# Transformer blocks with attention, PEER experts, gated recurrence and feed-forward layers

A Trainium2 kernel in raw Bass, and a series of changes to it. Each change is traced through the code, then its result is given.

The sync engine streams 245 weight chunks through the two slots of `raw`. The scalar engine copies each chunk into the four-slot ring `wh`, and the vector engine subtracts to leave the remainder in `wl`. The tensor engine forms each product with a streamed chunk by three matmuls over high and low parts and writes `ub`, `acc` or `mb` in PSUM, which the scalar and vector engines evacuate. Every hand-over is a counting semaphore: `raw_in`, `w_high` and `w_low` for weights, `c_done` for finished chunks, `u_free` for released `ub` units, and further families for attention, the expert gates `G` and the feed-forward stages. Inside the vector engine, `link` makes a step wait for its own completion through `dve`.

## The inputs

The reference program's inputs, by name, type and shape:

~~~text
x: float32 [1, 256, 1024]
norm1_w: float32 [1, 1024]
w_in: float32 [1, 1024, 6656]
b_gate: float32 [1, 2048]
diff_lq1: float32 [1, 64]
diff_lk1: float32 [1, 64]
diff_lq2: float32 [1, 64]
diff_lk2: float32 [1, 64]
diff_subln_w: float32 [1, 128]
chunk_rel_bias: float32 [1, 8, 257]
w_branch_diff: float32 [1, 1024, 1024]
w_branch_chunk: float32 [1, 512, 1024]
w_out: float32 [1, 1024, 1024]
norm2_w: float32 [1, 1024]
peer_wq: float32 [1, 1024, 1024]
peer_keys: float32 [1, 8, 2, 128, 64]
peer_u: float32 [1, 16384, 1024]
peer_v: float32 [1, 16384, 1024]
final_norm_w: float32 [1024]
ffn1_pre_g_2: float32 [1, 1024]
ffn1_w_gu_2: float32 [1, 1024, 5632]
ffn1_w_down_2: float32 [1, 2816, 1024]
ffn1_post_g_2: float32 [1, 1024]
mix_pre_g_2: float32 [1, 1024]
w_in_2: float32 [1, 1024, 1792]
conv_w_2: float32 [1, 4, 512]
conv_b_2: float32 [1, 512]
w_rg_2: float32 [1, 8, 64, 64]
b_rg_2: float32 [1, 512]
w_ig_2: float32 [1, 8, 64, 64]
b_ig_2: float32 [1, 512]
lru_lambda_2: float32 [1, 512]
sinks_2: float32 [1, 8]
g_lru_out_2: float32 [1, 512]
g_attn_out_2: float32 [1, 512]
w_o_2: float32 [1, 1024, 1024]
mix_post_g_2: float32 [1, 1024]
ffn2_pre_g_2: float32 [1, 1024]
ffn2_w_gu_2: float32 [1, 1024, 5632]
ffn2_w_down_2: float32 [1, 2816, 1024]
ffn2_post_g_2: float32 [1, 1024]
~~~

## The kernel

This version passes the check below. Parts that the changes do not touch are left out, as marked.

~~~python
import numpy as np
import concourse.bass as bass
import concourse.mybir as mybir
from contextlib import ExitStack
F32 = mybir.dt.float32
F32R = mybir.dt.float32r
I32 = mybir.dt.int32
U32 = mybir.dt.uint32
ALU = mybir.AluOpType
ACT = mybir.ActivationFunctionType
AX = mybir.AxisListType
P = 128
T = 256
TT = T // P
D = 1024
KD = D // P
EPS = 1e-6
HEADS = 8
SUB = 64
PEER_H, NKEY, TOPK = 8, 128, 16
D_FF = 2816
FT = D_FF // P
LT = 4
CONV = 4
MASKED = -1e30
LAM_INIT = 0.8 - 0.6
CW = 2048
RAW = 2
RING = 4
AHEAD = RING - 1
_sizes = [("qk", 12), ("vd", 4), ("vc", 2), ("gate", 8), ("bd", 4), ("bc", 2), ("out", 4),
          ("wq", 4), ("peer", 128), ("gu1", 22), ("dn1", 11), ("in2", 7), ("wo", 4),
          ("gu2", 22), ("dn2", 11)]
CH = {}
NCH = 0
for _name, _n in _sizes:
    CH[_name] = NCH
    NCH += _n
_usizes = [("qk", 12), ("gate", 8), ("bd", 4), ("bc", 4), ("wq", 4), ("gu1", 22),
           ("in2", 7), ("gu2", 22)]
UN = {}
_n0 = 0
for _name, _n in _usizes:
    UN[_name] = _n0
    _n0 += _n
QG = 4
QW = NKEY // QG
GT = 8
GROUPS = T // GT
NORMS = ["norm1_w", "norm2_w", "final_norm_w", "ffn1_pre_g_2", "ffn1_post_g_2", "mix_pre_g_2",
         "g_attn", "mix_post_g_2", "ffn2_pre_g_2", "ffn2_post_g_2"]
def build_program(nc, A, out):
    ctx = ExitStack()
    with ctx:
        def sem(name):
            return ctx.enter_context(nc.semaphore(name))
        def sb(name, shape, dt=F32, at=ctx):
            return at.enter_context(nc.sbuf_tensor(name, shape, dt))
        raw = sb("raw", [P, RAW, CW])
        wh = sb("wh", [P, RING, CW], F32R)
        wl = sb("wl", [P, RING, CW], F32R)
        resid = sb("resid", [P, TT, D])
        xh = sb("xh", [P, KD, T], F32R)
        xl = sb("xl", [P, KD, T], F32R)
# ... lines 65 to 133 left out
        G = sb("G", [P, 2, QW, T], at=st)
# ... lines 135 to 186 left out
        acc = ctx.enter_context(nc.psum_tensor("acc", [P, 4, 512], F32))
        ub = ctx.enter_context(nc.psum_tensor("ub", [P, 2, 512], F32))
        mb = ctx.enter_context(nc.psum_tensor("mb", [P, 2, 512], F32))
# ... lines 190 to 200 left out
        wb_used = sem("wb_used")
        x_in = sem("x_in")
        x_out = sem("x_out")
        consts = sem("consts")
        par1 = sem("par1")
# ... lines 206 to 215 left out
        at_ex = sem("at_ex")
        at_a = sem("at_a")
        at_t = sem("at_t")
        at_v = sem("at_v")
        at_o = sem("at_o")
        at_d = sem("at_d")
        lam_s = sem("lam_s")
        lam_e = sem("lam_e")
        bt_done = sem("bt_done")
        sk_ps = sem("sk_ps")
        sk_sb = sem("sk_sb")
        tk_x = sem("tk_x")
        tk_e = sem("tk_e")
        ix_in = sem("ix_in")
        ix_ps = sem("ix_ps")
        ix_sb = sem("ix_sb")
        ix_l = sem("ix_l")
        g_one1 = sem("g_one1")
        rows_go = sem("rows_go")
        g_eq = sem("g_eq")
        g_two = sem("g_two")
        g_ps = sem("g_ps")
        g_sb = sem("g_sb")
        pool_c = sem("pool_c")
        hd_g = sem("hd_g")
        hd_m = sem("hd_m")
        a_h = sem("a_h")
        a_l = sem("a_l")
        f_s = sem("f_s")
        f_f = sem("f_f")
        f_h = sem("f_h")
        f_l = sem("f_l")
        v2_sb = sem("v2_sb")
        x2_sb = sem("x2_sb")
        ls_z = sem("ls_z")
        ls_e = sem("ls_e")
        xc_ok = sem("xc_ok")
        rg_ps = sem("rg_ps")
        rg_sb = sem("rg_sb")
        la_ok = sem("la_ok")
        la_e = sem("la_e")
        m2_ok = sem("m2_ok")
        mu_ok = sem("mu_ok")
        yq_ok = sem("yq_ok")
        ss_ps = sem("ss_ps")
        yl_ok = sem("yl_ok")
        done = sem("done")
        block = ctx.enter_context(nc.Block())
        @block.sync
        def _(sp):
            stream = A["wstream"]
            for c in range(RAW):
                sp.dma_start(raw[:, c, :], stream[c]).then_inc(raw_in[c % RAW], 16)
            def load(c, slot):
                sp.wait_ge(w_low, c - RAW + 1)
                sp.dma_start(raw[:, slot, :],
                             stream[bass.ds(c, 1)].rearrange("a p n -> p (a n)")).then_inc(raw_in[slot], 16)
            pairs = (NCH - RAW) // 2
            with sp.Fori(0, pairs) as i:
                for j in range(2):
                    load(i * 2 + (RAW + j), j)
            for c in range(RAW + 2 * pairs, NCH):
                load(c, c % RAW)
            sp.wait_ge(done, 1)
            sp.dma_start(out.rearrange("(a p) d -> p a d", p=P), resid[:, :, :]).then_inc(x_out, 16)
            sp.wait_ge(x_out, 16)
        @block.gpsimd
        def _(pool):
            pool.dma_start(resid[:, :, :], A["x"].rearrange("(a p) d -> p a d", p=P)).then_inc(x_in, 16)
            def load_wb(n):
                if n >= 2:
                    pool.wait_ge(wb_used, n - 1)
                a = A[NORMS[n]]
                w = a.shape[1]
                pool.dma_start(wb[:, n % 2, 0:w], a.to_broadcast([P, w])).then_inc(wb_in[n % 2], 16)
            load_wb(0)
            load_wb(1)
            pool.memset(ident[:, :], 0.0).then_inc(pool_c, 1)
            pool.iota(iota[:, :], [[1, NKEY]], base=0, channel_multiplier=0,
                      allow_small_or_imprecise_dtypes=True).then_inc(consts, 1)
            pool.iota(ndi[:, :], [[1, T]], base=-P, channel_multiplier=-1,
                      allow_small_or_imprecise_dtypes=True).then_inc(consts, 1)
            pool.wait_ge(pool_c, 1)
            pool.affine_select(out=ident[:, :], in_=ident[:, :], compare_op=ALU.not_equal, fill=1.0,
                               base=0, pattern=[[-1, P]], channel_multiplier=1).then_inc(consts, 1)
            pool.dma_start(lq[:, :, :], A["lq"].to_broadcast([P, 4 * SUB])
                           .rearrange("p (a b) -> p a b", a=4)).then_inc(par1, 16)
            pool.dma_start(subw[:, :], A["subln"].to_broadcast([P, P])).then_inc(par1, 16)
            pool.dma_start(bgate[:, :], A["b_gate"]).then_inc(par1, 16)
            pool.dma_start(rb[:, :, :], A["rel"]).then_inc(rb_in, 16)
            pool.wait_ge(rb_in, 16)
            pool.memset(rb[0:SUB, :, T - SUB:T], MASKED).then_inc(rb_ok, 1)
            load_wb(2)
            pool.wait_ge(keys_go, 1)
            pool.dma_start(keysT[:, :, :], A["keys"]).then_inc(keys_in, 16)
            def rows(n, j):
                pool.wait_ge(g_ps, n - 1)
                pool.sem_inc(rows_go, 1)
                for k in range(GT):
                    last = pool.tensor_scalar(one1[:, j % 2, k, :], iota[:, :],
                                              i1c[:, j * GT + k:j * GT + k + 1], None, ALU.is_equal)
                last.then_inc(g_one1, 1)
            ncopy = 0
            def rows4(q, i):
                base = (q - 1) * 8 + i
                pool.wait_ge(g_one1, GROUPS + base * 4)
                pool.tensor_copy(i1c[:, :], i1T[:, bass.ds(i * (4 * GT), 4 * GT)]).then_inc(pool_c, 1)
                pool.wait_ge(pool_c, base + 2)
                for j in range(4):
                    rows(q * GROUPS + i * 4 + j, j)
            pool.wait_ge(ix_l, 2)
            for q in range(1, QG):
                with pool.Fori(0, 8) as i:
                    rows4(q, i)
            for n in range(3, 6):
                load_wb(n)
            pool.wait_ge(par2_go, 1)
            pool.memset(xin[:, :, 0:CONV - 1], 0.0).then_inc(x2_sb, 1)
            pool.memset(ones[:, :], 1.0).then_inc(x2_sb, 1)
            pool.memset(bd[:, :, :, :], 0.0).then_inc(pool_c, 1)
            pool.memset(m2[:, :], 0.0).then_inc(pool_c, 1)
            pool.dma_start(cols[:, :, :], A["cols"]).then_inc(par2, 16)
# ... lines 338 to 340 left out
            for g, name in enumerate(("w_rg", "w_ig")):
                for r in range(2):
                    pool.dma_start(bd[SUB * r:SUB * r + SUB, g, :, SUB * r:SUB * r + SUB],
                                   A[name][r]).then_inc(par2, 16)
            pool.affine_select(out=m2[:, :], in_=m2[:, :], compare_op=ALU.is_ge, fill=MASKED,
# ... lines 346 to 352 left out
        def _(act):
            def split(c, slot):
                act.wait_ge(raw_in[slot % RAW], arrived(c, slot))
                if not isinstance(c, int) or c >= RING:
                    act.wait_ge(c_done, c - RING + 1)
                act.copy(wh[:, slot, :], raw[:, slot % RAW, :]).then_inc(w_high, 1)
            def arrived(c, slot):
                return ((c - slot % RAW) // RAW) * 16 + 16 if isinstance(c, int) else \
                    (c - slot % RAW) * (16 // RAW) + 16
            def ahead(c):
                if isinstance(c, int) and c + AHEAD < NCH:
                    split(c + AHEAD, (c + AHEAD) % RING)
            def ahead_at(c, cmod):
                split(c + AHEAD, (cmod + AHEAD) % RING)
            nt = [0]
            def transposed(dh, dl, tiles, to=0):
                for g in range(tiles // 2):
                    act.wait_ge(t_ps, nt[0] + 1)
                    act.copy(dh[:, to + 2 * g:to + 2 * g + 2, :],
                             acc[:, g, :].rearrange("p (a b) -> p a b", a=2)).then_inc(t_high, 1)
                    nt[0] += 1
            def read_acc(dst, stage, banks=4):
                act.wait_ge(c_done, CH[stage] + dict(_sizes)[stage])
                for b in range(banks):
                    tt, nb = (b // 2, b % 2) if banks == 4 else (b, 0)
                    last = act.copy(dst[:, tt, nb * 512:nb * 512 + 512], acc[:, b, :])
                last.then_inc(c_read, 1)
            for c in range(AHEAD):
                split(c, c)
            transposed(xh, xl, KD)
            with act.Fori(0, 3) as i:
                for j in range(4):
                    ahead_at(i * 4 + j, j)
                    act.wait_ge(c_done, i * 4 + (j + 1))
                    act.copy(qkT[:, bass.ds(i * 8 + 2 * j, 2), :],
                             ub[:, j % 2, :].rearrange("p (a b) -> p a b", a=2)).then_inc(u_free, 1)
            for c in range(CH["vd"], CH["vd"] + 4):
                ahead(c)
            read_acc(vd, "vd")
            for c in range(CH["vc"], CH["vc"] + 2):
                ahead(c)
            read_acc(vc, "vc", banks=2)
            act.wait_ge(par1, 48)
            with act.Fori(0, 2) as i:
                for j in range(4):
                    ahead_at(i * 4 + (CH["gate"] + j), CH["gate"] + j)
                    act.wait_ge(c_done, i * 4 + (CH["gate"] + j + 1))
                    for k in range(2):
                        last = act.activation(gate[:, bass.ds(i * 8 + (2 * j + k), 1), :],
                                              ub[:, j % 2, k * T:k * T + T].rearrange("p (a b) -> p a b", a=1),
                                              ACT.Sigmoid, bias=bgate[:, bass.ds(i * 8 + (2 * j + k), 1)])
                    last.then_inc(u_free, 1)
            act.wait_ge(lam_s, 2)
            act.activation(lams[:, 2:4], lams[:, 0:2], ACT.Exp).then_inc(lam_e, 1)
            def attention(count, n0, sb_, pb_, pt_, mx_, r_, scale_of, blocks_of, nk_of, sink=None):
                def exps(n):
                    b = n % 2
                    nk = nk_of(n)
                    act.wait_ge(at_sm, n0 + n + 1)
                    for r in range(2):
                        act.activation(pb_[:, b, r, 0:nk], sb_[:, b, r, 0:nk], ACT.Exp,
                                       bias=mx_[:, b, r:r + 1], scale=scale_of(n),
                                       accum_out=r_[:, b, r:r + 1]).then_inc(at_ex, 1)
                    if sink is not None:
                        act.activation(es2[:, b, :], sd2[:, b, :], ACT.Exp).then_inc(la_e, 1)
                def turn(n):
                    b = n % 2
                    act.wait_ge(at_t, n0 + n + 1)
                    if n >= 2:
                        act.wait_ge(at_o, n0 + n - 1)
                    w = blocks_of(n)
                    act.copy(pt_[:, b, 0:w, :], ub[:, b, 0:w * P].rearrange("p (a b) -> p a b", a=w)
                             ).then_inc(at_v, 1)
# ... lines 426 to 438 left out
            for u in range(4):
                ahead(CH["wq"] + u)
                act.wait_ge(c_done, CH["wq"] + u + 1)
                act.copy(pqT[:, 2 * u:2 * u + 2, :],
                         ub[:, (UN["wq"] + u) % 2, :].rearrange("p (a b) -> p a b", a=2)).then_inc(u_free, 1)
            for n in range(4):
                tt, k = n // 2, n % 2
# ... lines 446 to 450 left out
            for tt in range(TT):
# ... lines 452 to 454 left out
                for k, dst in enumerate((i1T, i2T)):
                    act.copy(dst[:, tt * P:tt * P + P], mb[:, tt, k * P:k * P + P])
                act.copy(gTh[:, tt * P:tt * P + P].bitcast(F32R), mb[:, tt, 2 * P:3 * P]).then_inc(ix_sb, 1)
            def spread(n, b, tok, qb):
                act.wait_ge(g_ps, n + 1)
                act.copy(G[:, qb, :, tok], mb[:, b, 0:GT * QW].rearrange("p (t i) -> p i t", i=QW)
                         ).then_inc(g_sb, 1)
# ... lines 462 to 465 left out
            def iteration(q, i, first=False):
                m = i + 8 * q
                c = m * 4 + (C5 - 1)
                def gelu(k):
                    act.wait_ge(c_done, C5 + 1 if first and k == 0 else m * 4 + (C5 + 2 * k))
                    if not first:
                        act.wait_ge(a_l, m * 2 + (k - 1))
                    act.activation(hid[:, k, :, :].rearrange("p a b -> p (a b)"), ub[:, k, :], ACT.Gelu
                                   ).then_inc(hd_g, 1)
                def high(k):
                    act.wait_ge(hd_m, m * 2 + (k + 1))
                    act.copy(ah[:, k, :, :], hid[:, k, :, :]).then_inc(a_h, 1)
                def groups(a):
                    if q + 1 < QG:
                        for j in (a, a + 1):
                            spread(i * 4 + ((q + 1) * GROUPS + j), j % 2,
                                   bass.ds(i * (4 * GT) + j * GT, GT), (q + 1) % 2)
# ... lines 483 to 508 left out
            ahead(C5 + 127)
            read_acc(y_again, "peer")
            def ffn(gu, dn, nf):
                transposed(xh, xl, KD)
                C, U = CH[gu], UN[gu]
                def hidden(c, cmod, u, umod, n, b):
                    ahead_at(c, cmod)
                    act.wait_ge(c_done, c + 1)
                    if not isinstance(n, int) or n >= 2:
                        act.wait_ge(f_f, n - 1)
                    act.activation(fs[:, b, :], ub[:, umod % 2, 0:T], ACT.Silu).then_inc(f_s, 1)
                for j in range(2):
                    hidden(C + j, C + j, U + j, U + j, nf + j, j % 2)
                with act.Fori(0, 5) as i:
                    for j in range(2, 6):
                        hidden(i * 4 + (C + j), C + j, i * 4 + (U + j), U + j, i * 4 + (nf + j), j % 2)
                for c in range(CH[dn], CH[dn] + 11):
                    ahead(c)
                read_acc(y_again, dn)
            ffn("gu1", "dn1", 0)
            transposed(xh, xl, KD)
            act.wait_ge(x2_sb, 3)
            for u in range(7):
                ahead(CH["in2"] + u)
                act.wait_ge(c_done, CH["in2"] + u + 1)
                b = (UN["in2"] + u) % 2
                src = ub[:, b, :].rearrange("p (a b) -> p a b", a=2)
                if u < 2:
                    act.copy(xin[:, 2 * u:2 * u + 2, CONV - 1:], src).then_inc(u_free, 1)
                elif u < 4:
                    act.activation(gl[:, 2 * u - 4:2 * u - 2, :], src, ACT.Gelu_apprx_tanh).then_inc(u_free, 1)
                elif u < 6:
                    act.copy(q2T[:, 2 * u - 8:2 * u - 6, :], src).then_inc(u_free, 1)
                else:
                    act.copy(q2T[:, 4, :], src[:, 0, :]).then_inc(u_free, 1)
            act.copy(v2[:, :, :], mb[:, :, 0:P]).then_inc(v2_sb, 1)
            act.wait_ge(ls_z, 1)
            act.activation(lsg[:, 1, :], lsg[:, 0, :], ACT.Exp).then_inc(ls_e, 1)
            act.wait_ge(ls_z, 2)
            act.activation(lsg[:, 3, :], lsg[:, 2, :], ACT.Ln).then_inc(ls_e, 1)
            for t in range(LT):
                act.wait_ge(rg_ps, t + 1)
                act.activation(gr[:, t, :], acc[:, t, 0:T], ACT.Sigmoid, bias=cols[:, 5, t:t + 1])
                act.activation(gi[:, t, :], acc[:, t, T:2 * T], ACT.Sigmoid, bias=cols[:, 6, t:t + 1]
                               ).then_inc(rg_sb, 1)
            act.wait_ge(la_ok, 1)
            act.activation(th[:, :, :], la[:, :, :], ACT.Tanh).then_inc(la_e, 1)
            act.activation(la[:, :, :], la[:, :, :], ACT.Exp).then_inc(la_e, 1)
            attention(8, 24, s2_sb, p2_sb, p2T, smx2, rs2, lambda n: 1.0, lambda n: 2 * (1 + n % 2),
                      lambda n: P * (1 + n % 2), sink=True)
            act.wait_ge(m2_ok, 1)
            act.activation(th[:, :, :], th[:, :, :], ACT.Sqrt, scale=-1.0).then_inc(mu_ok, 1)
            transposed(xh, xl, 4, to=4)
            for c in range(CH["wo"], CH["wo"] + 4):
                ahead(c)
            read_acc(y_again, "wo")
            ffn("gu2", "dn2", 22)
        @block.vector
        def _(v):
            steps = [0]
            def link(ins):
                steps[0] += 1
                ins.then_inc(dve, 1)
                v.wait_ge(dve, steps[0])
            def low(c, slot):
                v.wait_ge(w_high, c + 1)
                v.tensor_tensor(wl[:, slot, :], raw[:, slot % RAW, :], wh[:, slot, :].bitcast(F32),
                                ALU.subtract).then_inc(w_low, 1)
            def ahead(c):
                if c + AHEAD < NCH:
                    low(c + AHEAD, (c + AHEAD) % RING)
            def ahead_at(c, cmod):
                low(c + AHEAD, (cmod + AHEAD) % RING)
            def rsqrt(dst, src, ti, ta, tb):
                link(v.tensor_scalar(ti, src.bitcast(I32), 1, None, ALU.logical_shift_right))
                link(v.tensor_scalar(dst.bitcast(I32), ti, -1.0, float(0x5F3759DF), ALU.mult, ALU.add))
                for _ in range(4):
                    link(v.tensor_tensor(ta, dst, dst, ALU.mult))
                    link(v.scalar_tensor_tensor(tb, ta, -0.5, src, ALU.mult, ALU.mult))
                    link(v.scalar_tensor_tensor(dst, tb, 1.5, dst, ALU.add, ALU.mult))
# ... lines 589 to 609 left out
            def go_transpose():
                v.engine_nop().then_inc(t_in, 1)
            def transposed(dh, dl, tiles, to=0):
                for g in range(tiles // 2):
                    v.wait_ge(t_high, nt[0] + 1)
                    v.tensor_tensor(dl[:, to + 2 * g:to + 2 * g + 2, :],
                                    acc[:, g, :].rearrange("p (a b) -> p a b", a=2),
                                    dh[:, to + 2 * g:to + 2 * g + 2, :].bitcast(F32),
                                    ALU.subtract).then_inc(t_low, 1)
                    nt[0] += 1
            for c in range(AHEAD):
                low(c, c)
            v.wait_ge(x_in, 16)
            rms(resid, y, junk[:, :])
            go_transpose()
# ... lines 625 to 664 left out
            def first_weights(n):
                b, nk = n % 2, P * (1 + n % 2)
                v.wait_ge(at_ex, 2 * n + 2)
                if n >= 2:
                    v.wait_ge(at_d, n - 1)
                if n < 16:
                    link(v.reciprocal(rr[:, b, :], rs[:, b, :]))
# ... lines 672 to 677 left out
            def first_output(n):
                b, j = n % 2, (n % 16) // 2
                v.wait_ge(at_o, n + 1)
                if n < 16:
                    v.tensor_copy(y[:, b, j * P:j * P + P], mb[:, b, 0:P]).then_inc(at_d, 1)
                else:
                    v.wait_ge(at_a, n + 1)
                    link(v.tensor_scalar(oc[:, b, j, 0:SUB], mb[:, b, 0:SUB], rr[:, b, 0:1], None, ALU.mult))
                    v.tensor_scalar(oc[:, b, j, SUB:P], mb[:, b, SUB:P], rr[:, b, 1:2], None, ALU.mult
                                    ).then_inc(at_d, 1)
            first_bias(0)
            for n in range(24):
# ... lines 690 to 694 left out
            first_output(23)
            v.wait_ge(at_d, 24)
            for tt in range(TT):
                for h in range(HEADS):
# ... lines 699 to 715 left out
            for u in range(4):
                ahead(CH["bd"] + u)
                n = UN["bd"] + u
                v.wait_ge(c_done, CH["bd"] + u + 1)
                v.tensor_tensor(mg[:, 2 * u:2 * u + 2, :], ub[:, n % 2, :].rearrange("p (a b) -> p a b", a=2),
                                gate[:, 2 * u:2 * u + 2, :], ALU.mult).then_inc(u_free, 1)
            for u in range(4):
                if u % 2 == 0:
                    ahead(CH["bc"] + u // 2)
                n = UN["bc"] + u
                v.wait_ge(c_done, CH["bc"] + u // 2 + 1)
                gslice = gate[:, 8 + 2 * u:10 + 2 * u, :]
                v.tensor_tensor(gslice, ub[:, n % 2, :].rearrange("p (a b) -> p a b", a=2),
                                gslice, ALU.mult).then_inc(u_free, 1)
                v.wait_ge(u_free, 2 + n + 1)
                m = mg[:, 2 * u:2 * u + 2, :]
                link(v.tensor_tensor(m, m, gslice, ALU.add))
# ... lines 733 to 740 left out
            def add_acc(src):
                ncd[0] += 1
                v.wait_ge(c_read, ncd[0])
                for tt in range(TT):
                    link(v.tensor_tensor(resid[:, tt, :], resid[:, tt, :], src[:, tt, :], ALU.add))
# ... lines 746 to 755 left out
                def each(items, ops):
                    for k, it in enumerate(items):
                        ins = ops(*it)
                        if k == len(items) - 1:
                            link(ins)
# ... lines 761 to 786 left out
                    link(v.tensor_tensor(work, cabf[:, s, :, :, None].to_broadcast(sq),
                                         iota[:, None, None, 0:TOPK].to_broadcast(sq), ALU.is_equal))
                    link(v.tensor_tensor(work, work, i16f[:, :, s, None, :].to_broadcast(sq), ALU.mult))
                    link(v.tensor_reduce(esel[:, s, :].rearrange("p (h k) -> p h k", h=PEER_H), work,
                                         AX.X, ALU.add))
                v.wait_ge(tk_e, tt + 1)
                link(v.tensor_reduce(gsum[:, :], gate_t[:, :, :], AX.X, ALU.add))
                link(v.reciprocal(grec[:, :], gsum[:, :]))
                v.tensor_tensor(gate_t[:, :, :], gate_t[:, :, :],
                                grec[:, :, None].to_broadcast([P, PEER_H, TOPK]), ALU.mult).then_inc(ix_in, 1)
                v.wait_ge(ix_sb, tt + 1)
                v.tensor_tensor(gTl[:, tt * P:tt * P + P].bitcast(F32R), mb[:, tt, 2 * P:3 * P],
                                gTh[:, tt * P:tt * P + P], ALU.subtract).then_inc(ix_l, 1)
            v.wait_ge(ix_l, 2)
            def second(n, b, tok, q):
                if not isinstance(n, int) or n >= 2:
                    v.wait_ge(g_ps, n - 1)
                shape = [P, GT, QW]
                v.wait_ge(g_two, n)
                v.tensor_tensor(one2[:, :, :], i2T[:, tok][:, :, None].to_broadcast(shape),
                                iota[:, None, q * QW:q * QW + QW].to_broadcast(shape), ALU.is_equal
                                ).then_inc(g_eq, 1)
                v.wait_ge(g_eq, n + 1)
                v.tensor_tensor(g2h[:, b, :, :], one2[:, :, :], gTh[:, tok][:, :, None].to_broadcast(shape),
                                ALU.mult)
                v.tensor_tensor(g2l[:, b, :, :], one2[:, :, :], gTl[:, tok][:, :, None].to_broadcast(shape),
                                ALU.mult).then_inc(g_two, 1)
            def first_rows(n, b, tok):
                shape = [P, GT, NKEY]
                v.tensor_tensor(one1[:, b, :, :], i1T[:, tok][:, :, None].to_broadcast(shape),
                                iota[:, None, :].to_broadcast(shape), ALU.is_equal).then_inc(g_one1, 1)
            for j in range(2):
                second(j, j, slice(j * GT, j * GT + GT), 0)
                first_rows(j, j, slice(j * GT, j * GT + GT))
            with v.Fori(1, GROUPS // 2) as i:
                for j in range(2):
                    tok = bass.ds(i * (2 * GT) + j * GT, GT)
                    second(i * 2 + j, j, tok, 0)
                    first_rows(i * 2 + j, j, tok)
            C5 = CH["peer"]
            def iteration(q, i, first=False):
                m = i + 8 * q
                c = m * 4 + (C5 - 1)
                def masks(a):
                    if q + 1 < QG:
                        for j in (a, a + 1):
                            second(i * 4 + ((q + 1) * GROUPS + j), j % 2,
                                   bass.ds(i * (4 * GT) + j * GT, GT), q + 1)
                def gated(k):
                    v.wait_ge(hd_g, m * 2 + (k + 1))
                    v.wait_ge(g_sb, GROUPS * (q + 1))
                    v.tensor_tensor(hid[:, k, :, :], hid[:, k, :, :],
                                    G[:, q % 2, bass.ds(i * 4 + 2 * k, 2), :], ALU.mult).then_inc(hd_m, 1)
                def lowpart(k):
                    v.wait_ge(a_h, m * 2 + (k + 1))
                    v.tensor_tensor(al[:, k, :, :], hid[:, k, :, :], ah[:, k, :, :].bitcast(F32),
                                    ALU.subtract).then_inc(a_l, 1)
# ... lines 844 to 872 left out
            def ffn(gu, dn, nf):
# ... lines 874 to 876 left out
                C, U = CH[gu], UN[gu]
                def hidden(c, cmod, umod, n, b, dst):
                    ahead_at(c, cmod)
                    v.wait_ge(f_s, n + 1)
                    if not isinstance(n, int) or n >= 2:
                        v.wait_ge(f_l, n - 1)
                    v.tensor_tensor(ff[:, b, :], fs[:, b, :], ub[:, umod % 2, T:2 * T], ALU.mult
                                    ).then_inc(f_f, 1)
                    v.wait_ge(f_f, n + 1)
                    v.tensor_copy(fh[:, dst, :], ff[:, b:b + 1, :]).then_inc(u_free, 1)
                    v.wait_ge(u_free, 2 + U - nf + n + 1)
                    v.tensor_tensor(fl[:, dst, :], ff[:, b:b + 1, :], fh[:, dst, :].bitcast(F32),
                                    ALU.subtract).then_inc(f_l, 1)
# ... lines 890 to 926 left out
            link(v.tensor_scalar(lsg[:, 3, :], lsg[:, 3, :], -8.0, None, ALU.mult))
            v.wait_ge(u_free, 2 + UN["in2"] + 2)
            for t in range(LT):
                link(v.tensor_scalar(xc[:, t, :], xin[:, t, 0:T], cols[:, 0, t:t + 1], cols[:, 4, t:t + 1],
# ... lines 931 to 944 left out
            link(v.tensor_tensor(gr[:, :, :], la[:, :, :], la[:, :, :], ALU.mult))
            v.scalar_tensor_tensor(th[:, :, :], gr[:, :, :], 1.0, th[:, :, :], ALU.add, ALU.mult
                                   ).then_inc(m2_ok, 1)
            def win_bias(n):
                b, nk, j = n % 2, P * (1 + n % 2), n // 2
                v.wait_ge(at_sc, 24 + n + 1)
                v.scalar_tensor_tensor(s2_sb[:, b, :, 0:nk], acc[:, 2 * b:2 * b + 2, 0:nk], 0.125,
                                       m2[:, None, T - nk:T].to_broadcast([P, 2, nk]),
                                       ALU.mult, ALU.add).then_inc(at_b, 1)
                v.wait_ge(at_b, 24 + n + 1)
                link(v.tensor_reduce(mx2[:, b, :], s2_sb[:, b, :, 0:nk], AX.X, ALU.max))
                link(v.tensor_tensor(mx2[:, b, :], mx2[:, b, :], sinkb[:, j, :], ALU.max))
                link(v.tensor_scalar(smx2[:, b, :], mx2[:, b, :], -1.0, None, ALU.mult))
                v.tensor_tensor(sd2[:, b, :], smx2[:, b, :], sinkb[:, j, :], ALU.add).then_inc(at_sm, 1)
            def win_weights(n):
                b = n % 2
                v.wait_ge(la_e, 2 + n + 1)
                v.wait_ge(at_ex, 2 * (24 + n) + 2)
                if n >= 2:
                    v.wait_ge(at_d, 24 + n - 1)
                link(v.tensor_tensor(rs2[:, b, :], rs2[:, b, :], es2[:, b, :], ALU.add))
                v.reciprocal(rr2[:, b, :], rs2[:, b, :]).then_inc(at_a, 1)
            def win_output(n):
                b, j = n % 2, n // 2
                v.wait_ge(at_o, 24 + n + 1)
                v.wait_ge(at_a, 24 + n + 1)
                link(v.tensor_scalar(o2[:, b, j, 0:SUB], mb[:, b, 0:SUB], rr2[:, b, 0:1], None, ALU.mult))
                v.tensor_scalar(o2[:, b, j, SUB:P], mb[:, b, SUB:P], rr2[:, b, 1:2], None, ALU.mult
                                ).then_inc(at_d, 1)
            v.wait_ge(x2_sb, 3)
            win_bias(0)
            for n in range(8):
                if n + 1 < 8:
                    win_bias(n + 1)
                win_weights(n)
                if n >= 1:
                    win_output(n - 1)
            win_output(7)
            v.wait_ge(at_d, 32)
            o2f = o2[:, :, :, :].rearrange("p a b c -> p a (b c)")
            rms(o2f, o2f, junk_again[:, 0:512], width=512)
# ... lines 986 to 990 left out
            link(ins)
            v.wait_ge(u_free, 2 + UN["in2"] + 4)
            link(v.tensor_tensor(hs[:, :, :], hs[:, :, :], gl[:, :, :], ALU.mult))
            v.tensor_tensor(gr[:, :, :], hs[:, :, :], hs[:, :, :], ALU.mult).then_inc(yq_ok, 1)
            v.wait_ge(ss_ps, 1)
            link(v.tensor_scalar(wv[:, :], ub[:, 0, 0:T], 1.0 / 512, EPS, ALU.mult, ALU.add))
            rsqrt(wr_[:, :], wv[:, :], wi_[:, :], wa_[:, :], wb_[:, :])
            for t in range(LT):
# ... lines 999 to 1015 left out
        def _(pe):
# ... lines 1017 to 1033 left out
            def three(dst, stand, move, first, last):
                (sh, sl), (mh, ml) = stand, move
                pe.matmul(dst, sh, mh, start=first, stop=False)
                pe.matmul(dst, sh, ml, start=False, stop=False)
                return pe.matmul(dst, sl, mh, start=False, stop=last)
            def unit(slot, u, ubank, kt=KD, at=0, sh=xh, sl=xl, tiles=2):
                if u is not None:
                    pe.wait_ge(u_free, u + 1)
                for t in range(tiles):
                    for k in range(kt):
                        o = at + (t * kt + k) * P
                        last = three(ub[:, ubank, t * T:t * T + T],
                                     (wh[:, slot, o:o + P], wl[:, slot, o:o + P]),
                                     (sh[:, k, :], sl[:, k, :]), k == 0, k == kt - 1)
                return last
            def unit_chunk(c, cmod, u, umod, tiles=2):
                pe.wait_ge(w_low, c + 1)
                unit(cmod % RING, u, umod % 2, tiles=tiles).then_inc(c_done, 1)
            def acc_chunk(c, cmod, sh, sl, k0, first, last, width=2):
                pe.wait_ge(w_low, c + 1)
                slot = cmod % RING
                for k in range(4 // width):
                    for tt in range(TT):
                        for nb in range(width):
                            o = (k * width + nb) * 512
                            tok = slice(tt * P, tt * P + P)
                            ins = three(acc[:, tt * width + nb, :],
                                        (sh[:, k0 + k, tok], sl[:, k0 + k, tok]),
                                        (wh[:, slot, o:o + 512], wl[:, slot, o:o + 512]),
                                        first and k == 0, last and k == 4 // width - 1)
                ins.then_inc(c_done, 1)
            transpose(y, KD)
            pe.wait_ge(t_low, nt[0])
# ... lines 1067 to 1078 left out
            def attention(count, n0, q_of, k_of, pb_, pt_, v_of, single_of):
                def scores(n):
                    b = n % 2
                    nk = P * (1 + b)
                    if n >= 2:
                        pe.wait_ge(at_b, n0 + n - 1)
                    for r in range(2):
                        rows = slice(SUB * r, SUB * r + SUB)
                        last = pe.matmul(acc[:, 2 * b + r, 0:nk], q_of(n)[rows, b * P:b * P + P],
                                         k_of(n)[rows, 0:nk], start=True, stop=True)
                    last.then_inc(at_sc, 1)
                def turn(n):
                    b = n % 2
                    pe.wait_ge(at_a, n0 + n + 1)
                    at = 0
                    for r in range(1 if single_of(n) else 2):
                        for kb in range(1 + b):
                            last = pe.transpose(ub[:, b, at:at + P], pb_[:, b, r, kb * P:kb * P + P],
                                                ident[:, :])
                            at += P
                    last.then_inc(at_t, 1)
                def output(n):
                    b = n % 2
                    pe.wait_ge(at_v, n0 + n + 1)
                    if n >= 2:
                        pe.wait_ge(at_d, n0 + n - 1)
                    parts = 1 if single_of(n) else 2
                    w = P // parts
                    for r in range(parts):
                        for kb in range(1 + b):
                            last = pe.matmul(mb[:, b, r * w:r * w + w], pt_[:, b, r * (1 + b) + kb, :],
                                             v_of(n, kb, r, w), start=kb == 0, stop=kb == b)
                    last.then_inc(at_o, 1)
# ... lines 1112 to 1119 left out
            pe.wait_ge(c_read, 2)
            pe.wait_ge(u_free, 2 + UN["bd"])
            def v1(n, kb, r, w):
                j = (n % 16) // 2
                return (vd if n < 16 else vc)[:, kb, j * P + r * w:j * P + r * w + w]
# ... lines 1125 to 1130 left out
            for u in range(4):
                pe.wait_ge(w_low, CH["bd"] + u + 1)
                n = UN["bd"] + u
                unit((CH["bd"] + u) % RING, n, n % 2, sh=odh, sl=odl).then_inc(c_done, 1)
            for c in range(CH["bc"], CH["bc"] + 2):
                pe.wait_ge(w_low, c + 1)
                for k in range(2):
                    n = UN["bc"] + 2 * (c - CH["bc"]) + k
                    last = unit(c % RING, n, n % 2, kt=4, at=k * 2 * 4 * P, sh=och, sl=ocl)
                last.then_inc(c_done, 1)
            pe.wait_ge(bt_done, 4)
            for k in range(4):
# ... lines 1143 to 1145 left out
            for u in range(4):
                unit_chunk(CH["wq"] + u, CH["wq"] + u, UN["wq"] + u, UN["wq"] + u)
            pe.wait_ge(u_free, 2 + UN["wq"] + 4)
            pe.wait_ge(keys_in, 16)
            for n in range(4):
# ... lines 1151 to 1166 left out
            def spread(n, b):
                pe.wait_ge(g_two, n + 1)
                pe.wait_ge(g_one1, n + 1)
                if not isinstance(n, int) or n >= 2:
                    pe.wait_ge(g_sb, n - 1)
                for k in range(GT):
                    dst = mb[:, b, k * QW:k * QW + QW]
                    pe.matmul(dst, one1[:, b, k, :], g2h[:, b, k, :], start=True, stop=False)
                    last = pe.matmul(dst, one1[:, b, k, :], g2l[:, b, k, :], start=False, stop=True)
                last.then_inc(g_ps, 1)
# ... lines 1177 to 1185 left out
                def groups(a):
                    if q + 1 < QG:
                        for j in (a, a + 1):
                            spread(i * 4 + ((q + 1) * GROUPS + j), j % 2)
                def values(c, cmod, k, start=False):
                    pe.wait_ge(a_l, m * 2 if k == 1 else m * 2 + 1)
                    acc_chunk(c, cmod, ah[:, k, :, :], al[:, k, :, :], 0, start, False)
                def hidden(c, cmod, k):
                    if not (first and k == 0):
                        pe.wait_ge(hd_g, m * 2 + (k - 1))
                    unit_chunk(c, cmod, None, k)
# ... lines 1197 to 1217 left out
            def ffn(gu, dn, nf):
                transpose(y_again, KD)
                pe.wait_ge(t_low, nt[0])
                C, U = CH[gu], UN[gu]
                for j in range(2):
                    unit_chunk(C + j, C + j, U + j, U + j)
                with pe.Fori(0, 5) as i:
                    for j in range(2, 6):
                        unit_chunk(i * 4 + (C + j), C + j, i * 4 + (U + j), U + j)
                pe.wait_ge(f_l, nf + FT)
                for k in range(11):
                    acc_chunk(CH[dn] + k, CH[dn] + k, fh, fl, 2 * k, k == 0, k == 10)
# ... lines 1230 to 1237 left out
            for tt in range(TT):
                for k in range(KD):
                    o = (KD + k) * P
                    tok = slice(tt * P, tt * P + P)
                    last = three(mb[:, tt, 0:P], (xh[:, k, tok], xl[:, k, tok]),
                                 (wh[:, c % RING, o:o + P], wl[:, c % RING, o:o + P]), k == 0, k == KD - 1)
            last.then_inc(c_done, 1)
            pe.wait_ge(par2, 96)
            for t in range(LT):
                pe.wait_ge(xc_ok, t + 1)
                pe.matmul(acc[:, t, 0:T], bd[:, 0, t, :], xc[:, t, :], start=True, stop=True)
                pe.matmul(acc[:, t, T:2 * T], bd[:, 1, t, :], xc[:, t, :], start=True, stop=True
                          ).then_inc(rg_ps, 1)
            pe.wait_ge(u_free, 2 + UN["in2"] + 7)
            pe.wait_ge(v2_sb, 1)
            pe.wait_ge(rg_sb, LT)
# ... lines 1254 to 1265 left out
def layout(inputs):
    n = {k: np.asarray(a) for k, a in inputs.items()}
    def tiles(w):
        k, m = w.shape
        return w.reshape(k // P, P, m // P, P).transpose(2, 1, 0, 3)
    def chunks(t):
        per = CW // (t.shape[2] * P)
        return t.reshape(t.shape[0] // per, per, P, -1).transpose(0, 2, 1, 3).reshape(-1, P, CW)
    def wide(w):
        k, m = w.shape
        per = CW // m
        return w.reshape(k // P // per, per, P, m).transpose(0, 2, 1, 3).reshape(-1, P, CW)
# ... lines 1278 to 1295 left out
    def by_pair(a, axis):
        shape = a.shape[:axis] + (2, 4, SUB) + a.shape[axis + 1:]
        return a.reshape(shape).swapaxes(axis, axis + 1).reshape(a.shape)
# ... lines 1299 to 1303 left out
    def columns(a):
        return np.ascontiguousarray(a.reshape(-1, P).T)
    rev = np.pad(n["chunk_rel_bias"][0][:, ::-1], ((0, 0), (P - 1, P - 1)), mode="edge")
    rel = np.stack([rev[:, P - 1 - q:P - 1 - q + T] for q in range(P)])
    A = {
# ... lines 1309 to 1324 left out
def kernel(**inputs):
    import concourse.bacc as _bacc
    from concourse.bass_utils import run_bass_kernel_spmd as _run
    arrays = layout(inputs)
    nc = _bacc.Bacc("TRN2", target_bir_lowering=False, num_devices=1)
    A = {k: nc.dram_tensor(f"in_{k}", a.shape, mybir.dt.from_np(a.dtype), kind="ExternalInput").ap()
         for k, a in arrays.items()}
    out = nc.dram_tensor("out_x", (T, D), F32, kind="ExternalOutput").ap()
    build_program(nc, A, out)
    r = _run(nc, [{f"in_{k}": a for k, a in arrays.items()}], core_ids=[0])
    return r.results[0]["out_x"].reshape(1, T, D)
~~~

## The check

Each version is built for the chip and then run in the instruction-level simulator with its race detector on. The run must end, and the outputs must be finite and agree with the reference within bounds. A version can fail by a data race (a PSUM bank conflict among them), a semaphore race, a deadlock, NaN or inf, wrong values, a read of memory that it has not written, or a refusal by the build. The simulator fills memory that was never written with NaN and refuses most reads of bytes that still belong to an earlier tile.

## Change 1, to the kernel above

~~~diff
--- before.py
+++ after.py
@@ -380,7 +380,12 @@
             for c in range(AHEAD):
                 split(c, c)
             transposed(xh, xl, KD)
-            with act.Fori(0, 3) as i:
+            for j in range(4):
+                ahead(j)
+                act.wait_ge(c_done, j + 1)
+                act.copy(qkT[:, 2 * j:2 * j + 2, :],
+                         ub[:, j % 2, :].rearrange("p (a b) -> p a b", a=2)).then_inc(u_free, 1)
+            with act.Fori(1, 3) as i:
                 for j in range(4):
                     ahead_at(i * 4 + j, j)
                     act.wait_ge(c_done, i * 4 + (j + 1))
@@ -802,7 +807,8 @@
                 if not isinstance(n, int) or n >= 2:
                     v.wait_ge(g_ps, n - 1)
                 shape = [P, GT, QW]
-                v.wait_ge(g_two, n)
+                if not isinstance(n, int) or n >= 1:
+                    v.wait_ge(g_two, n)
                 v.tensor_tensor(one2[:, :, :], i2T[:, tok][:, :, None].to_broadcast(shape),
                                 iota[:, None, q * QW:q * QW + QW].to_broadcast(shape), ALU.is_equal
                                 ).then_inc(g_eq, 1)
~~~

The first four turns of the scalar engine's `qkT` copy loop are written out with plain integers ahead of a shorter `Fori(1, 3)`, and `second` skips its `g_two` wait when `n` is 0. Two things are to be checked: whether the peeled `ahead(j)` calls keep the slots and the `raw_in` and `c_done` thresholds of the loop, and whether `one2` has no pending reader when `second` first writes it.

`ahead(j)` gets plain integers and calls `split` for c = 3, 4, 5, 6 with slots 3, 0, 1, 2. At i = 0 the loop's `ahead_at(i * 4 + j, j)` gave the same c and `(cmod + AHEAD) % RING`. The integer arm of `arrived` gives 32, 48, 48, 64; the loop arm, `(c - slot % RAW) * (16 // RAW) + 16`, gives the same four. On `c_done` the loop waited for 0, 1, 2, 3; the integer form drops only the 0, for slot 3, which `split(c, c)` over c = 0 to 2 had not filled. Each copy waits for `j + 1`, and the four together fill `qkT` tiles 0 to 7. `Fori(1, 3)` continues with chunks 4 to 11, so twelve `u_free` increments remain.

`second` writes `one2` first, and its two products read it. `second(j, j, ...)` with j = 0 is the first call, and a wait for `g_two` to reach 0 passes at any count, so skipping it releases nothing. n = 1 satisfies `n >= 1`, and loop expressions are not `int`; both keep the wait.

Verdict: it passes the check.

Result: the version passed the check.

## Change 2, to the kernel above

~~~diff
--- before.py
+++ after.py
@@ -36,7 +36,7 @@
 for _name, _n in _sizes:
     CH[_name] = NCH
     NCH += _n
-_usizes = [("qk", 12), ("gate", 8), ("bd", 4), ("bc", 4), ("wq", 4), ("gu1", 22),
+_usizes = [("qk", 12), ("gate", 8), ("bd", 4), ("bc", 4), ("wq", 4), ("peer", 64), ("gu1", 22),
            ("in2", 7), ("gu2", 22)]
 UN = {}
 _n0 = 0
~~~

The table `_usizes` gains a `peer` entry of 64 units between `wq` and `gu1`, which moves the `UN` offsets of `gu1`, `in2` and `gu2` up by 64. Two things are to be checked: whether `u_free` receives increments enough to reach every threshold computed from the moved offsets, and whether writers and readers of `ub` still agree on the bank that each unit uses.

With the new entry `UN["gu1"]` is 96 instead of 32. The printed releases before that stage are 12 for `qk`, 8 for `gate`, and 4 each for `bd`, `bc` and `wq`, 32 in all; with the two that `2 + UN["wq"] + 4` counts in, `u_free` stands at 34. The expert stage takes its units by `unit_chunk(c, cmod, None, k)`, which makes no `u_free` wait, and its `gelu` reader raises `hd_g`. The first `gu1` unit runs `pe.wait_ge(u_free, u + 1)` with u = 96, so it needs 97.

The next releases are `v.tensor_copy(fh[:, dst, :], ...).then_inc(u_free, 1)`. That copy follows `f_f`, which follows `v.wait_ge(f_s, n + 1)`. `f_s` is raised by the scalar engine's Silu after `act.wait_ge(c_done, c + 1)` with c = `CH["gu1"]`, and that increment belongs to the unit the tensor engine is holding. Tensor, scalar and vector engines wait in a ring.

The banks are not at fault: 64 is even, so `umod % 2` is unchanged for writer and readers alike. The ring leaves all three engines stopped.

Verdict: it deadlocks.

Result: the version deadlocked.

~~~text
DeadlockException: Deadlock detected!
simulate(): machine quiescent with 52 timeline(s) still parked — deadlock:
  core 0 I-1316: parked on SemWait { wait: SyncWait { sync_type: semaphore, id: 104, ant_name: Some("c_done"), wait_mode: sem_ge_imm, wait_value: Some(169), wait_reg: None }, receive_overhead_ns: 8 }
  core 0 I-1318: parked on DeviceAcquire { device: Engine { engine: Activation, component: WAIT_STAGE }, role: OTHER, parts: DeviceParts { mask: 65535, mode: 0 } }
  core 0 I-332: parked on SemWait { wait: SyncWait { sync_type: semaphore, id: 123, ant_name: Some("par2_go"), wait_mode: sem_ge_imm, wait_value: Some(1), wait_reg: None }, receive_overhead_ns: 35 }
  core 0 I-333: parked on DeviceAcquire { device: Engine { engine: Pool, component: WAIT_STAGE }, role: OTHER, parts: DeviceParts { mask: 65535, mode: 0 } }
[cut]
~~~

## Change 3, to the kernel above

~~~diff
--- before.py
+++ after.py
@@ -960,8 +960,6 @@
                 b = n % 2
                 v.wait_ge(la_e, 2 + n + 1)
                 v.wait_ge(at_ex, 2 * (24 + n) + 2)
-                if n >= 2:
-                    v.wait_ge(at_d, 24 + n - 1)
                 link(v.tensor_tensor(rs2[:, b, :], rs2[:, b, :], es2[:, b, :], ALU.add))
                 v.reciprocal(rr2[:, b, :], rs2[:, b, :]).then_inc(at_a, 1)
             def win_output(n):
~~~

The wait on `at_d` that `win_weights` made from its third turn on is removed. Two things are to be checked: whether both reads of `rr2[:, b, :]` in `win_output(n - 2)` are ordered before the `reciprocal` that rewrites it, and whether the `la_e` and `at_ex` waits alone ensure that `es2` and `rs2` hold turn `n`'s values when they are added.

The loop runs `win_bias(n + 1)`, `win_weights(n)`, `win_output(n - 1)`, so `win_output(n - 2)` precedes `win_weights(n)` on the same vector queue. Its read of `rr2[:, b, 0:1]` is under `link`; its read of `rr2[:, b, 1:2]` carries only the `at_d` increment. Before the `reciprocal` stands `link(v.tensor_tensor(rs2[:, b, :], ...))`, which waits on `dve` for an instruction queued behind both reads. The Trainium skill's VectorE page reports a semaphore or one intervening operation as enough even for a read after a write. Here both lie between, n = 7 included, where no `win_bias` follows.

Earlier attention made 24 turns of two `at_ex` increments, so `2 * (24 + n) + 2` means both exponentials of turn n have finished `rs2`. `la_e` had two from `la`, so `2 + n + 1` means `es2` of turn n is written. Turn n + 2 overwrites these slots only after `at_sm` from `win_bias(n + 2)`, which is queued behind this addition. The values are turn n's.

Verdict: it passes the check.

Result: the version passed the check.
